# Attention softmax: the sink term of the windowed branch joins the probability row, with the row tiles, the exponential and the normalisation step adapted

A Trainium2 kernel in Tile, reviewed for correctness before it was run.

## The reference

~~~python
import jax
import jax.numpy as jnp
from jax import lax
import numpy as np
D_MODEL = 1024
BATCH = 1
SEQ = 1024
DEPTH = 1
GRID_W = 64
CTX_LEN = 256
HEAD_DIM = 64
A_HEADS = 8
A_KV_HEADS = 2
A_GROUPS = A_HEADS // A_KV_HEADS
B_HEADS = 8
B_KV_HEADS = 2
B_GROUPS = B_HEADS // B_KV_HEADS
WINDOW = 128
BLOCK = 128
ROPE_THETA = 10000.0
D_FF = 2816
CONV_WIDTH = 3
LN_EPS = 1e-5
QK_EPS = 1e-6
N_MOD = 6
DEEPNORM_ALPHA = (2.0 * DEPTH) ** 0.25
DEEPNORM_BETA = (8.0 * DEPTH) ** -0.25
OFF_QA = 0
OFF_KA = OFF_QA + A_HEADS * HEAD_DIM
OFF_VA = OFF_KA + A_KV_HEADS * HEAD_DIM
OFF_QB = OFF_VA + A_KV_HEADS * HEAD_DIM
OFF_KB = OFF_QB + B_HEADS * HEAD_DIM
OFF_VB = OFF_KB + B_KV_HEADS * HEAD_DIM
OFF_GA = OFF_VB + B_KV_HEADS * HEAD_DIM
OFF_GB = OFF_GA + D_MODEL
IN_COLS = OFF_GB + D_MODEL
kernel_name = "hybrid_window_axial_gqa_convffn_dit_layer"
def _layer_norm(x, g, b):
    xf = x.astype(jnp.float32)
    mu = jnp.mean(xf, axis=-1, keepdims=True)
    var = jnp.mean(jnp.square(xf - mu), axis=-1, keepdims=True)
    return ((xf - mu) * lax.rsqrt(var + LN_EPS) * g + b).astype(x.dtype)
def _qk_rms(t, g):
    tf = t.astype(jnp.float32)
    return (tf * lax.rsqrt(jnp.mean(tf * tf, axis=-1, keepdims=True) + QK_EPS) * g).astype(t.dtype)
def _axial_rope_tables(n_tok, dtype):
    pos = jnp.arange(n_tok, dtype=jnp.int32)
    rows = (pos // GRID_W).astype(jnp.float32)
    cols = (pos % GRID_W).astype(jnp.float32)
    n_freq = HEAD_DIM // 4
    inv_freq = ROPE_THETA ** (-jnp.arange(n_freq, dtype=jnp.float32) / n_freq)
    ang_r = rows[:, None, None] * inv_freq
    ang_c = cols[:, None, None] * inv_freq
    return (jnp.cos(ang_r).astype(dtype), jnp.sin(ang_r).astype(dtype),
            jnp.cos(ang_c).astype(dtype), jnp.sin(ang_c).astype(dtype))
def _rotate_half(t, cos, sin):
    t1, t2 = jnp.split(t, 2, axis=-1)
    return jnp.concatenate([t1 * cos - t2 * sin, t2 * cos + t1 * sin], axis=-1)
def _rope_2d(t, tables):
    cos_r, sin_r, cos_c, sin_c = tables
    t_row, t_col = jnp.split(t, 2, axis=-1)
    return jnp.concatenate([_rotate_half(t_row, cos_r, sin_r), _rotate_half(t_col, cos_c, sin_c)], axis=-1)
def _gqa_scores(q, k):
    return jnp.einsum("bqhgd,bkhd->bhgqk", q, k).astype(jnp.float32) * (HEAD_DIM ** -0.5)
def _gqa_values(p, v):
    return jnp.einsum("bhgqk,bkhd->bqhgd", p.astype(v.dtype), v)
def _sink_softmax(scores, sink):
    sink = sink.astype(jnp.float32)[:, :, None, None]
    m = jnp.maximum(jnp.max(scores, axis=-1, keepdims=True), sink)
    e = jnp.exp(scores - m)
    return e / (jnp.sum(e, axis=-1, keepdims=True) + jnp.exp(sink - m))
def _windowed_attention(q, k, v, k_ctx, v_ctx, sink):
    bsz, n_tok = q.shape[:2]
    pad = ((0, 0), (BLOCK, BLOCK), (0, 0), (0, 0))
    k_pad = jnp.pad(k, pad)
    v_pad = jnp.pad(v, pad)
    ctx_mask = jnp.ones((BLOCK, k_ctx.shape[1]), dtype=bool)
    def one_block(i):
        start = i * BLOCK
        q_blk = lax.dynamic_slice_in_dim(q, start, BLOCK, axis=1)
        k_blk = jnp.concatenate([lax.dynamic_slice_in_dim(k_pad, start, 3 * BLOCK, axis=1), k_ctx], axis=1)
        v_blk = jnp.concatenate([lax.dynamic_slice_in_dim(v_pad, start, 3 * BLOCK, axis=1), v_ctx], axis=1)
        q_pos = start + jnp.arange(BLOCK)
        k_pos = start - BLOCK + jnp.arange(3 * BLOCK)
        band = ((jnp.abs(q_pos[:, None] - k_pos[None, :]) <= WINDOW)
                & (k_pos[None, :] >= 0) & (k_pos[None, :] < n_tok))
        mask = jnp.concatenate([band, ctx_mask], axis=1)
        scores = jnp.where(mask, _gqa_scores(q_blk, k_blk), -jnp.inf)
        return _gqa_values(_sink_softmax(scores, sink), v_blk)
    out = lax.map(one_block, jnp.arange(n_tok // BLOCK))
    return jnp.moveaxis(out, 0, 1).reshape(bsz, n_tok, -1)
def _global_attention(q, k_all, v_all):
    bsz, n_tok = q.shape[:2]
    def one_block(i):
        q_blk = lax.dynamic_slice_in_dim(q, i * BLOCK, BLOCK, axis=1)
        p = jax.nn.softmax(_gqa_scores(q_blk, k_all), axis=-1)
        return _gqa_values(p, v_all)
    out = lax.map(one_block, jnp.arange(n_tok // BLOCK))
    return jnp.moveaxis(out, 0, 1).reshape(bsz, n_tok, -1)
def _merge_branches(o_a, o_b, gate_logits, w_branch_a, w_branch_b, w_out):
    g_a, g_b = jnp.split(jax.nn.sigmoid(gate_logits), 2, axis=-1)
    return (g_a * (o_a @ w_branch_a) + g_b * (o_b @ w_branch_b)) @ w_out
def _context_kv(h_c, w_in, b_in, k_norm_g):
    bsz, n_ctx, _ = h_c.shape
    kv_a = (h_c @ w_in[:, OFF_KA:OFF_QB] + b_in[OFF_KA:OFF_QB]).reshape(bsz, n_ctx, 2 * A_KV_HEADS, HEAD_DIM)
    kv_b = (h_c @ w_in[:, OFF_KB:OFF_GA] + b_in[OFF_KB:OFF_GA]).reshape(bsz, n_ctx, 2 * B_KV_HEADS, HEAD_DIM)
    k_a, v_a = jnp.split(kv_a, 2, axis=2)
    k_b, v_b = jnp.split(kv_b, 2, axis=2)
    return (k_a, v_a, _qk_rms(k_b, k_norm_g), v_b)
def _latent_token_mixer(h, kv_ctx, w_in, b_in, sink, q_norm_g, k_norm_g,
                        w_branch_a, w_branch_b, w_out, rope):
    bsz, n_tok, _ = h.shape
    k_a_c, v_a_c, k_b_c, v_b_c = kv_ctx
    proj = h @ w_in + b_in
    def heads(lo, hi, n):
        return proj[..., lo:hi].reshape(bsz, n_tok, n, HEAD_DIM)
    q_a = _rope_2d(heads(OFF_QA, OFF_KA, A_HEADS), rope).reshape(bsz, n_tok, A_KV_HEADS, A_GROUPS, HEAD_DIM)
    k_a = _rope_2d(heads(OFF_KA, OFF_VA, A_KV_HEADS), rope)
    v_a = heads(OFF_VA, OFF_QB, A_KV_HEADS)
    q_b = _rope_2d(_qk_rms(heads(OFF_QB, OFF_KB, B_HEADS), q_norm_g), rope).reshape(
        bsz, n_tok, B_KV_HEADS, B_GROUPS, HEAD_DIM)
    k_b = _rope_2d(_qk_rms(heads(OFF_KB, OFF_VB, B_KV_HEADS), k_norm_g), rope)
    v_b = heads(OFF_VB, OFF_GA, B_KV_HEADS)
    o_a = _windowed_attention(q_a, k_a, v_a, k_a_c, v_a_c, sink.reshape(A_KV_HEADS, A_GROUPS))
    o_b = _global_attention(q_b, jnp.concatenate([k_b, k_b_c], axis=1), jnp.concatenate([v_b, v_b_c], axis=1))
    return _merge_branches(o_a, o_b, proj[..., OFF_GA:], w_branch_a, w_branch_b, w_out)
def _context_token_mixer(h_c, kv_ctx, w_in, b_in, sink, q_norm_g, w_branch_a, w_branch_b, w_out):
    bsz, n_ctx, _ = h_c.shape
    k_a_c, v_a_c, k_b_c, v_b_c = kv_ctx
    q_a = (h_c @ w_in[:, OFF_QA:OFF_KA] + b_in[OFF_QA:OFF_KA]).reshape(bsz, n_ctx, A_KV_HEADS, A_GROUPS, HEAD_DIM)
    q_b = _qk_rms((h_c @ w_in[:, OFF_QB:OFF_KB] + b_in[OFF_QB:OFF_KB]).reshape(bsz, n_ctx, B_HEADS, HEAD_DIM),
                  q_norm_g).reshape(bsz, n_ctx, B_KV_HEADS, B_GROUPS, HEAD_DIM)
    gate_logits = h_c @ w_in[:, OFF_GA:] + b_in[OFF_GA:]
    o_a = _gqa_values(_sink_softmax(_gqa_scores(q_a, k_a_c), sink.reshape(A_KV_HEADS, A_GROUPS)), v_a_c)
    o_b = _gqa_values(jax.nn.softmax(_gqa_scores(q_b, k_b_c), axis=-1), v_b_c)
    return _merge_branches(o_a.reshape(bsz, n_ctx, -1), o_b.reshape(bsz, n_ctx, -1), gate_logits,
                           w_branch_a, w_branch_b, w_out)
def _conv_ffn(h, w_up, conv_w, conv_b, w_down):
    u = h @ w_up
    half = CONV_WIDTH // 2
    u = lax.conv_general_dilated(u, conv_w[:, None, :], window_strides=(1,), padding=((half, half),),
                                 dimension_numbers=("NWC", "WIO", "NWC"),
                                 feature_group_count=u.shape[-1]) + conv_b
    gate, val = jnp.split(u, 2, axis=-1)
    return (jax.nn.silu(gate) * val) @ w_down
def setup_inputs(seed: int = 0) -> dict:
    key = jax.random.key(seed)
    ks = jax.random.split(key, 24)
    f32 = jnp.float32
    def normal(k, shape, scale):
        return jax.random.normal(k, shape, f32) * scale
    L = DEPTH
    return {
        "x": normal(ks[0], (BATCH, SEQ, D_MODEL), 1.0),
        "c": normal(ks[1], (BATCH, D_MODEL), 1.0),
        "ctx": normal(ks[2], (BATCH, CTX_LEN, D_MODEL), 1.0),
        "c_ctx": normal(ks[3], (D_MODEL,), 1.0),
        "w_mod": normal(ks[4], (L, D_MODEL, N_MOD * D_MODEL), 0.5 * D_MODEL ** -0.5),
        "b_mod": normal(ks[5], (L, N_MOD * D_MODEL), 0.02),
        "w_in": normal(ks[6], (L, D_MODEL, IN_COLS), D_MODEL ** -0.5),
        "b_in": normal(ks[7], (L, IN_COLS), 0.02),
        "attn_sink": normal(ks[8], (L, A_HEADS), 0.5),
        "q_norm_g": 1.0 + normal(ks[9], (L, HEAD_DIM), 0.05),
        "k_norm_g": 1.0 + normal(ks[10], (L, HEAD_DIM), 0.05),
        "w_branch_a": normal(ks[11], (L, A_HEADS * HEAD_DIM, D_MODEL), (A_HEADS * HEAD_DIM) ** -0.5),
        "w_branch_b": normal(ks[12], (L, B_HEADS * HEAD_DIM, D_MODEL), (B_HEADS * HEAD_DIM) ** -0.5),
        "w_out": normal(ks[13], (L, D_MODEL, D_MODEL), DEEPNORM_BETA * D_MODEL ** -0.5),
        "ln1_g": 1.0 + normal(ks[14], (L, D_MODEL), 0.05),
        "ln1_b": normal(ks[15], (L, D_MODEL), 0.02),
        "w_up": normal(ks[16], (L, D_MODEL, 2 * D_FF), D_MODEL ** -0.5),
        "conv_w": normal(ks[17], (L, CONV_WIDTH, 2 * D_FF), CONV_WIDTH ** -0.5),
        "conv_b": normal(ks[18], (L, 2 * D_FF), 0.02),
        "w_down": normal(ks[19], (L, D_FF, D_MODEL), DEEPNORM_BETA * D_FF ** -0.5),
        "ln2_g": 1.0 + normal(ks[20], (L, D_MODEL), 0.05),
        "ln2_b": normal(ks[21], (L, D_MODEL), 0.02),
    }
def reference(x, c, ctx, c_ctx, w_mod, b_mod, w_in, b_in, attn_sink, q_norm_g, k_norm_g,
              w_branch_a, w_branch_b, w_out, ln1_g, ln1_b, w_up, conv_w, conv_b, w_down,
              ln2_g, ln2_b):
    n_tok = x.shape[1]
    rope = _axial_rope_tables(n_tok, x.dtype)
    for l in range(DEPTH):
        last = l == DEPTH - 1
        mod = jax.nn.silu(c) @ w_mod[l] + b_mod[l]
        shift1, scale1, gate1, shift2, scale2, gate2 = jnp.split(mod[:, None, :], N_MOD, axis=-1)
        n_mod_c = 2 if last else N_MOD
        mod_c = jax.nn.silu(c_ctx) @ w_mod[l, :, :n_mod_c * D_MODEL] + b_mod[l, :n_mod_c * D_MODEL]
        mods_c = jnp.split(mod_c, n_mod_c)
        h_c = ctx * (1.0 + mods_c[1]) + mods_c[0]
        kv_ctx = _context_kv(h_c, w_in[l], b_in[l], k_norm_g[l])
        h = x * (1.0 + scale1) + shift1
        y = _latent_token_mixer(h, kv_ctx, w_in[l], b_in[l], attn_sink[l], q_norm_g[l], k_norm_g[l],
                                w_branch_a[l], w_branch_b[l], w_out[l], rope)
        x = _layer_norm(DEEPNORM_ALPHA * x + gate1 * y, ln1_g[l], ln1_b[l])
        h = x * (1.0 + scale2) + shift2
        y = _conv_ffn(h, w_up[l], conv_w[l], conv_b[l], w_down[l])
        x = _layer_norm(DEEPNORM_ALPHA * x + gate2 * y, ln2_g[l], ln2_b[l])
        if not last:
            y_c = _context_token_mixer(h_c, kv_ctx, w_in[l], b_in[l], attn_sink[l], q_norm_g[l],
                                       w_branch_a[l], w_branch_b[l], w_out[l])
            ctx = _layer_norm(DEEPNORM_ALPHA * ctx + mods_c[2] * y_c, ln1_g[l], ln1_b[l])
            h_c = ctx * (1.0 + mods_c[4]) + mods_c[3]
            y_c = _conv_ffn(h_c, w_up[l], conv_w[l], conv_b[l], w_down[l])
            ctx = _layer_norm(DEEPNORM_ALPHA * ctx + mods_c[5] * y_c, ln2_g[l], ln2_b[l])
    return x
_drawn_inputs = setup_inputs
def setup_inputs(seed=0):
    import zlib
    import numpy as np
    out = dict(_drawn_inputs(seed))
    spreads = {}
    factors = {'ctx': 8.0,
     'c_ctx': 4.175,
     'b_mod': 6.204,
     'b_in': 8.0,
     'attn_sink': 8.0,
     'q_norm_g': 8.0,
     'k_norm_g': 8.0,
     'w_branch_a': 3.036,
     'ln1_b': 2.857,
     'conv_b': 8.0,
     'ln2_b': 2.756}
    for name, (base, spread) in spreads.items():
        noise = np.random.default_rng([zlib.crc32(name.encode()), seed]).standard_normal(out[name].shape)
        drawn = base * np.exp(spread * noise) if base else spread * noise
        out[name] = jnp.asarray(drawn.astype(out[name].dtype))
    for name, factor in factors.items():
        out[name] = (out[name] * factor).astype(out[name].dtype)
    return out
~~~

## The kernel before

This version passed the check below.

Parts that the change does not touch are left out, as marked.

~~~python
from contextlib import ExitStack
import concourse.bass as bass
import concourse.tile as tile
from concourse import mybir
from concourse._compat import with_exitstack
F32 = mybir.dt.float32
R32 = mybir.dt.float32r
AF = mybir.ActivationFunctionType
ALU = mybir.AluOpType
AX = mybir.AxisListType
P = 128
D = 1024
T = 1024
NC = 256
KT = 8
NT = 8
HD = 64
NK = T + NC
FF = 2816
NF = FF // P
GRID = 64
LN_EPS = 1e-5
QK_EPS = 1e-6
ALPHA = 2.0 ** 0.25
HALF = 512
FBIG = 3.0e38
POOL_LO = (3,), (2, 6)
PLAG = 1, 2
VL = 1
NXT = 17
LAG = 3, 3
FILL = (18, 25), (25, 31)
XPOS = 2
SPAN = 0.8, 0.85
# ... lines 35 to 38 left out
NCL = 3
LN2_S = slice(0, 512), slice(512, 768), slice(768, 1024)
S1 = 0, 1
KVB = 2
GORD = 3, 4, 4, 1, 4
PWB = 5
DAH = 3
D3AT = (7, 5), (7, 9), (4, 1), (4, 4), (4, 7), (4, 10), (5, 2)
NXS = 5
RAWB = 3
OTP = (0, 0),
OTO = (0, 0), (0, 1), (1, 0), (1, 1)
OTK = 4
PSU = 6, 7, 2, 3, 4, 5, 0, 1
PSO = 4, 5, 0, 1, 7, 6, 2, 3
UE = "vector", "vector", "vector", "vector", "vector", "gpsimd", "gpsimd"
LN2_P = 2, 2, 2
GAP = 1
NWARM = 28
WRING = 4
LN1_S = slice(0, 512), slice(512, 768), slice(768, 1024)
VOFF = 0.0
VSPAN = 1.0
VSC = 0, 1
DNS = {u0 + 2 * n + (u0 == 20): (n, j0, j1) for u0, j0, j1 in ((16, 0, 4), (20, 4, 8), (24, 8, 11)) for n in range(3)}
# ... lines 64 to 70 left out
):
    nc = tc.nc
    PSUM = bass.MemoryType.PSUM
# ... lines 74 to 85 left out
    const = ctx.enter_context(tc.tile_pool(name="const", bufs=1, side="left"))
    def ctile(shape, dt, name):
        return const.tile(shape, dt, tag=name, name=name)
# ... lines 89 to 93 left out
    negsink = ctile([P, 8], F32, "negsink")
    sinkb = ctile([P, 8], F32, "sinkb")
    bgc = ctile([P, 16], F32, "bgc")
    ln1c = ctile([P, 16], F32, "ln1c")
# ... lines 98 to 108 left out
    dpool = ctx.enter_context(tc.tile_pool(name="dpool", bufs=1, space=bass.MemoryType.DRAM))
    NH = NF // 2
    td = [dpool.tile([P, 4, HALF], F32, tag=f"td{j}", name=f"td{j}") for j in range(NH)]
    g2d = [dpool.tile([P, T], F32, tag=f"g2{j}", name=f"g2d{j}") for j in range(NH)]
    zd = [dpool.tile([P, T], F32, tag=f"zd{f}", name=f"zd{f}") for f in range(KT)]
    sgd = [dpool.tile([P, T], F32, tag=f"sg{f}", name=f"sgd{f}") for f in range(2 * KT)]
    hp = tc.alloc_tile_pool(name="hp", bufs=1, side="left", reuse_waits="tile")
    hfree = [(hp, f"H{n}") for n in range(19)]
    hslot = {}
    def ht(name, shape=(P, T), dt=F32):
        hslot[name] = pool, tag = hfree.pop(0)
        return pool.tile(list(shape), dt, tag=tag, name=name, bufs=1)
# ... lines 121 to 123 left out
    qp = tc.alloc_tile_pool(name="qp", bufs=1, side="right", reuse_waits="tile")
    maskr = qp.tile([P, 2, P], R32, tag="mask", name="maskr")
    ph1 = tc.alloc_tile_pool(name="ph1", bufs=1, side="right", reuse_waits="tile")
    ps1 = tc.alloc_tile_pool(name="ps1", bufs=8, space=PSUM, reuse_waits="tile")
    def acc_tile(name, dt=F32):
        return ps1.tile([P, 512], dt, tag="acc", name=name)
    ropet = ht("ropet", (P, 2, NT, HD))
    ropec, ropes = ropet[:, 0], ropet[:, 1]
    gcol = ph1.tile([P, 2, HD], F32, tag="gcol", name="gcol")
    def pw(name, shape=(P, 512), dt=F32):
        return ph1.tile(list(shape), dt, tag="pw", name=name, bufs=PWB)
    def raw(name):
        return ph1.tile([P, 512], F32, tag="raw", name=name, bufs=RAWB)
    def wsplit(wr, nm, le="vector"):
        wh = ph1.tile([P, 512], R32, tag="wp", name=f"wh{nm}", bufs=8)
        wl = ph1.tile([P, 512], R32, tag="wp", name=f"wl{nm}", bufs=8)
        split(wr, wh, wl, nc.scalar, getattr(nc, le))
        return wh, wl
    def bias_tile(src, nm):
        b = ph1.tile([P, 512], F32, tag="bias", name=nm, bufs=2)
        nc.sync.dma_start(b, src.partition_broadcast(P))
        return b
    hTp = tc.alloc_tile_pool(name="hTp", bufs=1, side="right", reuse_waits="tile")
    sc, scc = ht("sc"), ht("scc")
    rows = {}
    def spread_load(src, n, engs):
        rows[n] = ht(f"row{n}")
        hput(f"row{n}")
        for m, eng in enumerate(engs):
            w = P // len(engs)
# ... lines 154 to 156 left out
    def tmp(name):
        t = ht(name)
        hput(name)
        return t
    def mod(w, row, bias, o):
        nc.vector.tensor_tensor_reduce(out=w, in0=w, in1=row, scale=1.0, scalar=bias, op0=ALU.mult, op1=ALU.add,
                                       accum_out=o)
    hT = []
    Q = {}
# ... lines 166 to 189 left out
    def modulate(k):
        last = k + 1 == KT
        if k:
            if not last:
                w0.append([ph1.tile([P, 512], R32, tag="wp", name=f"w{a}qb{k + 1}", bufs=8) for a in "hl"])
# ... lines 195 to 197 left out
        hh = hTp.tile([P, T], R32, tag="hT", name=f"hh{k}", bufs=16)
        hl = hTp.tile([P, T], R32, tag="hT", name=f"hl{k}", bufs=16)
# ... lines 200 to 206 left out
        if k == 0:
            product(1, 0)
            w = [ph1.tile([P, 512], R32, tag="wp", name=f"w{a}qb0", bufs=8) for a in "hl"]
# ... lines 210 to 226 left out
    E = mybir.EngineType
# ... lines 228 to 265 left out
    def constants():
# ... lines 267 to 272 left out
        nc.sync.dma_start(mtmp[:, 0:2 * P], mask_in)
        nc.sync.dma_start(sinkb, sink.partition_broadcast(P))
        nc.sync.dma_start(ln1c, ln1)
        nc.sync.dma_start(ln2c, ln2)
    def prepare():
        nc.vector.tensor_scalar(out=gcol[:, 0], in0=gcol[:, 0], scalar1=0.125, scalar2=None, op0=ALU.mult)
        nc.vector.tensor_copy(maskr.rearrange("p a b -> p (a b)"), mtmp[:, 0:2 * P])
        nc.vector.tensor_copy(identr, ident)
        nc.vector.tensor_scalar(out=negsink, in0=sinkb, scalar1=-1.0, scalar2=None, op0=ALU.mult)
    def bc(ap, H):
        return ap.unsqueeze(1).to_broadcast([P, H, HD])
# ... lines 284 to 304 left out
    def rms_scale(x3, H, nm, sq, ss=None, late=False):
        if not late:
            rms_square(x3, sq)
        if ss is None:
            ss = ph1.tile([P, 8], F32, tag="ss", name=f"ss{nm}", bufs=4)[:, 0:H]
# ... lines 310 to 329 left out
    def qpost(br, t):
# ... lines 331 to 337 left out
        def s1():
            st["tb"] = ph1.tile([P, 2, HD], F32, tag="tb", name=f"tbq{t}", bufs=4)
# ... lines 340 to 356 left out
    KL, KC, VT = [], [], []
    def kv_alloc():
        KL.extend(ht(f"KL{h}", dt=R32) for h in range(4))
        KC.append(ht("KC", (P, 4, NC), R32))
        VT.extend(ht(f"VT{t}", (P, 2, 4, P), R32) for t in range(5))
    def kv_post(t, kv):
        st = {}
        kb = kv[:, 128:256].rearrange("p (h d) -> p h d", d=HD)
        def s1():
# ... lines 366 to 370 left out
            st["ss"] = rms_scale(kb, 2, f"k{t}", tp[3])
            if t < NT:
                st["tb"] = ph1.tile([P, 2, HD], F32, tag="tb", name=f"tbk{t}", bufs=4)
                gfold(st["tb"], 1, t, nc.vector)
                rope(nc.vector, kv[:, 0:128], kv[:, 0:128], 2, ropec[:, t], ropes[:, t], f"ka{t}", tp[0], tp[1])
            nc.gpsimd.tensor_tensor(out=vt[:, :, HD:P], in0=v3, in1=vt[:, :, 0:HD].bitcast(F32), op=ALU.subtract)
        def s2():
            rms_apply(kb, 2, st["ss"])
            tp = st["tp"]
            if t < NT:
                tb = st["tb"]
                rope(nc.vector, kv[:, 128:256], kv[:, 128:256], 2, tb[:, 0], tb[:, 1], f"kb{t}", tp[2], tp[3])
            else:
                nc.gpsimd.tensor_tensor(out=kb, in0=kb, in1=bc(gcol[:, 1], 2), op=ALU.mult)
            st["ks"] = ks = pw(f"ks{t}", (P, 4, P), R32)
            k3 = kv[:, 0:256].rearrange("p (h d) -> p h d", d=HD)
            split(k3, ks[:, :, 0:HD], ks[:, :, HD:P], nc.vector, nc.vector)
        def s3():
            ks = st["ks"]
            tr = acc_tile(f"ktr{t}", R32).rearrange("p (h q) -> p h q", h=4)
            for h in range(4):
                nc.tensor.transpose(tr[:, h], ks[:, h], identr)
            if t < NT:
                for h in range(4):
                    (nc.vector.tensor_copy if t == NT - 1 else nc.scalar.copy)(KL[h][:, t * P:(t + 1) * P], tr[:, h])
            else:
                nc.scalar.copy(KC[0][:, :, (t - NT) * P:(t - NT + 1) * P], tr)
        return [s1] + [lambda: None] * GAP + [s2, s3]
    class Unit:
        def __init__(self, br, i, g):
            self.br, self.i, self.g = br, i, g
            self.id = f"{br}_{i}_{g}"
            if br == 1:
                self.k0, self.w, self.nc_ = 0, T, 2
                self.kt = list(range(10))
            else:
                w = [j for j in (i - 1, i, i + 1) if 0 <= j < NT]
                self.k0, self.w, self.nc_ = w[0] * P, len(w) * P, 1
                self.kt = w + [8, 9]
            self.pc = {}
        def qprep(self, mk=None):
            nm = self.id
            q3 = qtile(self.br, self.i)[:, self.g * 256:(self.g + 1) * 256].rearrange("p (h d) -> p h d", d=HD)
            qs = qp.tile([P, 4, P], R32, tag="qs", name=f"qs{nm}", bufs=1)
            split(q3, qs[:, :, 0:HD], qs[:, :, HD:P], nc.gpsimd, nc.gpsimd)
            tr = (mk or pt_tile)(f"qtr{nm}", R32)
            for h in range(4):
                nc.tensor.transpose(tr[:, h * P:(h + 1) * P], qs[:, h], identr)
            q1 = qp.tile([P, 512], R32, tag="q1", name=f"q1{nm}", bufs=2)
            q2 = qp.tile([P, 512], R32, tag="q2", name=f"q2{nm}", bufs=2)
            nc.scalar.copy(q1, tr)
            nc.sync.dma_start(q2[0:HD].bitcast(F32), q1[HD:P].bitcast(F32))
            nc.sync.dma_start(q2[HD:P].bitcast(F32), q1[0:HD].bitcast(F32))
            self.q = q1, q2
        def qk(self, o, h, ks, stop=True):
            hs = slice(h * P, (h + 1) * P)
            nc.tensor.matmul(o, self.q[0][:, hs], ks, start=True, stop=False)
            nc.tensor.matmul(o, self.q[1][:, hs], ks, start=False, stop=stop)
        def begin(self):
            self.nm = small(f"nm_{self.id}", (P, 4))
            self.sm = small(f"sm_{self.id}", (P, 4))
            self.other = negsink[:, self.g * 4:self.g * 4 + 4]
        def qscale(self, t):
            return t[:, self.i, self.g * 4:self.g * 4 + 4]
        def lat(self, h):
            kh = self.br * 2 + self.g
            s = None if self.w == 256 and h in S1 else s_tile(f"s{self.id}_{h}")
            if s is None:
                s = pt_tile(f"s{self.id}_{h}")
                self.qk(s[:, 0:256], h, KL[kh][:, self.k0:self.k0 + 256], False)
                if self.i == 0:
                    nc.tensor.matmul(s[:, 128:256], identr, maskr[:, 1], start=False, stop=True)
                else:
                    nc.tensor.matmul(s[:, 0:128], identr, maskr[:, 0], start=False, stop=True)
                self.qk(s[:, 256:512], h, KC[0][:, kh])
                o = s
            elif self.br == 1:
                for c in (0, 512):
                    self.qk(s[:, c:c + 512], h, KL[kh][:, c:c + 512])
                o = s
            else:
                w = self.w
                l = s[:, 512 - w:512]
                self.qk(l, h, KL[kh][:, self.k0:self.k0 + w], False)
                if w == 384:
                    nc.tensor.matmul(l.rearrange("p (a b) -> p a b", b=P)[:, 0::2, :], identr, maskr,
                                     start=False, stop=True)
                elif self.i == 0:
                    nc.tensor.matmul(l[:, 128:256], identr, maskr[:, 1], start=False, stop=True)
                else:
                    nc.tensor.matmul(l[:, 0:128], identr, maskr[:, 0], start=False, stop=True)
                self.qk(s[:, 512:512 + NC], h, KC[0][:, kh])
                o = s[:, 512 - w:512 + NC]
            hs = slice(h, h + 1)
            if self.br:
                p = self.pc[h]
                row, out = p, p[:, 0:T]
            else:
                if h % 2 == 0:
                    self.pair = p_tile(f"p{self.id}_{h}").rearrange("p (a b) -> p a b", a=2)
                out = row = self.pair[:, h % 2, 0:self.w + NC]
            nc.vector.tensor_scalar(out=out, in0=o, scalar1=self.qscale(nqs)[:, hs] if self.br else -1.0,
                                    scalar2=self.other[:, hs], op0=ALU.mult, op1=ALU.min, accum_out=self.nm[:, hs])
            nc.scalar.activation(row, row, AF.Exp, bias=self.nm[:, hs], scale=-1.0, accum_out=self.sm[:, hs])
            self.pc[h] = row
        def cxp(self, h0):
            kh = self.br * 2 + self.g
            s = pt_tile(f"sx{self.id}_{h0}")
            for n, h in enumerate((h0, h0 + 1)):
                self.qk(s[:, n * NC:(n + 1) * NC], h, KC[0][:, kh])
            for n, h in enumerate((h0, h0 + 1)):
                hs = slice(h, h + 1)
                self.pc[h] = p = p_tile(f"p{self.id}_{h}")
                nc.vector.tensor_scalar(out=p[:, T:NK], in0=s[:, n * NC:(n + 1) * NC], scalar1=self.qscale(nqs)[:, hs],
                                        scalar2=FBIG, op0=ALU.mult, op1=ALU.min, accum_out=self.other[:, hs])
        def norm(self):
            hc = slice(self.g * 4, self.g * 4 + 4)
            f = small(f"f_{self.id}", (P, 4))
            nc.vector.tensor_tensor(out=f, in0=self.nm, in1=sinkb[:, hc], op=ALU.add)
            nc.scalar.activation(f, f, AF.Exp)
            nc.vector.tensor_tensor(out=self.sm, in0=self.sm, in1=f, op=ALU.add)
            nc.vector.reciprocal(self.sm, self.sm)
        def rows(self):
            tr = pt_tile(f"str{self.id}")
            nc.tensor.transpose(tr[0:4, 0:P], self.sm, ident)
            self.rb = att.tile([P, 2, P], F32, tag="rb", name=f"rb{self.id}", bufs=2)
            row = self.rb[0:4, 0]
            if self.br:
                nc.vector.reciprocal(row, tr[0:4, 0:P])
            else:
                nc.scalar.copy(row, tr[0:4, 0:P])
            dn = dpool.tile([4, P], F32, tag=f"dn{self.id}", name=f"dn{self.id}")
            tokens.append(f"dn{self.id}")
            nc.sync.dma_start(dn, row)
            for a in range(2):
                nc.sync.dma_start(self.rb[a * HD:(a + 1) * HD],
                                  dn.rearrange("(b a) q -> a b q", a=2)[a].partition_broadcast(HD))
        def score_steps(self):
            steps = [lambda h=h: self.lat(h) for h in range(4)]
            if not self.br:
                return steps + [self.norm]
            steps.insert(2, lambda: self.cxp(2))
            return steps
        def context(self):
            self.begin()
            if self.br:
                self.other = small(f"nmc_{self.id}", (P, 4))
                self.cxp(0)
        def pslice(self, h, n):
            return self.pc[h][:, n * P:(n + 1) * P]
        def value_steps(self):
            nm, kt = self.id, self.kt
            vh = self.br * 2 + self.g
            last = self.id == f"1_{NT - 1}_1"
            parts = {}
            def tr_step(n):
                tr = pt_tile(f"ptr{nm}_{n}")
                for h in range(4):
                    nc.tensor.transpose(tr[:, h * P:(h + 1) * P], self.pslice(h, n), ident)
                hi = att.tile([P, 512], R32, tag="pth", name=f"pth{nm}_{n}", bufs=4)
                lo = att.tile([P, 512], R32, tag="ptl", name=f"ptl{nm}_{n}", bufs=4)
                pooled = n in POOL_LO[self.br] and not last
                if pooled:
                    rw = side_tile()
                    nc.scalar.copy(rw, tr)
                    split(rw, hi, lo, nc.gpsimd, nc.gpsimd)
                else:
                    nc.scalar.copy(hi, tr)
                    nc.vector.tensor_tensor(out=lo, in0=tr, in1=hi.bitcast(F32), op=ALU.subtract)
                parts[n] = hi, lo
                return pooled
            def av_step(n):
                first = self.left == len(kt)
                self.left -= 1
                if first:
                    self.av = ps2.tile([P, 512], F32, tag="av", name=f"av{nm}")
                hi, lo = parts.pop(n)
                v = VT[kt[n] // 2][:, kt[n] % 2, vh]
                nc.tensor.matmul(self.av, v, hi, start=first, stop=False)
                nc.tensor.matmul(self.av, v, lo, start=False, stop=self.left == 0)
            def out_step():
                av = self.av
                avs = side_tile()
                nc.scalar.copy(avs, av)
                up = att.tile([HD, 512], F32, tag="up", name=f"up{nm}", bufs=1)
                nc.gpsimd.tensor_scalar(out=up, in0=avs[HD:P], scalar1=1.0, scalar2=0.0, op0=ALU.mult, op1=ALU.add)
                ot = att.tile([P, 2, P], F32, tag="ot", name=f"ot{nm}", bufs=1)
                oe = nc.gpsimd if self.br and not last else nc.vector
                for h in range(2):
                    oe.tensor_tensor(out=ot[h * HD:(h + 1) * HD],
                                     in0=avs[0:HD].rearrange("p (a b q) -> p a b q", b=2, q=P)[:, :, h],
                                     in1=up.rearrange("p (a b q) -> p a b q", b=2, q=P)[:, :, h], op=ALU.add)
                nc.gpsimd.tensor_tensor(out=ot, in0=ot, in1=self.rb, op=ALU.mult)
                hf = self.i // 4
                qs = slice((self.i % 4) * P, (self.i % 4 + 1) * P)
                split(ot, otile(self.br, hf, 0, self.g)[:, :, qs], otile(self.br, hf, 1, self.g)[:, :, qs],
                      nc.gpsimd, nc.gpsimd)
            def step(ns):
                pooled = [tr_step(n) for n in ns]
                for n, pl in zip(ns, pooled):
                    clk[0] += 1
                    avq.append((self, n, clk[0] + LAG[self.br] + (PLAG[self.br] if pl else 0)))
                    av_issue()
            self.left = len(kt)
            self.av_step, self.out_step = av_step, out_step
            g = 1 + self.br
            steps = [lambda n=n: step(range(n, n + g)) for n in range(0, len(kt), g)]
            steps.insert(3 if self.br else 2 if self.i else len(steps), self.rows)
            return steps
    tokens = []
    sd = {}
    def wd_sums(n, j0, j1):
        def a(r, c):
            return w_dn[c * NH + j0:c * NH + j1][:, :, 4 * r:4 * r + 4].rearrange("n p f q -> p n (f q)")
        def put(key, src, *more):
            tag = tokens.pop()
            t = dpool.tile([P, j1 - j0, HALF], F32, tag=tag, name=f"sd{key}_{j0}")
            for j in range(j0, j1):
                sd[key, j] = t[:, j - j0]
# ... lines 590 to 605 left out
    def fetch_raw():
        while raws[0] < len(rawq) and raws[0] - raws[1] < RAWB:
# ... lines 608 to 617 left out
            if NT in tiles:
                cx = ph1.tile([P, NC], F32, tag="cx", name=f"cx{k}", bufs=2)
                nc.sync.dma_start(cx, ctxT[k])
            rawt[key] = wr, cx
    def prefetch(gi, k):
# ... lines 623 to 637 left out
        if cx is not None:
            nc.scalar.activation(cx, cx, AF.Identity, bias=modx[:, k:k + 1], scale=modx[:, 8 + k:9 + k])
            c = [ph1.tile([P, NC], R32, tag="ch", name=f"c{a}{k}", bufs=4) for a in "hl"]
# ... lines 641 to 648 left out
    def fetch():
        n = len(fetched)
        if n < total:
            pool, tag = wring[n % WRING]
            w = pool.tile([P, T], F32, tag=tag, name=f"wml{n}", bufs=1)
            nc.sync.dma_start(w, wmodT[late[n][0]])
            fetched.append(w)
    def mods(us):
        span[0] += us
        while done[0] < min(int(total * span[0] / span[1] + 0.01), total):
            col, row, o = late[done[0]]
            fetch()
            mod(fetched[done[0]], row, bmc[:, col:col + 1], o)
            done[0] += 1
            if done[0] == total:
# ... lines 664 to 667 left out
    def gate(f, hf):
# ... lines 669 to 674 left out
        if done[0] < total:
            if hf == 0:
                pool, tag = sring[f % 2]
                sgp[0] = pool.tile([P, 2, HALF], F32, tag=tag, name=f"sg{f}", bufs=1)
            sg = sgp[0][:, hf]
        else:
            sg = ph1.tile([P, HALF], F32, tag="sg", name=f"sg{f}_{hf}", bufs=2)
# ... lines 682 to 689 left out
    def side_step():
        turn[0] += 1
        n = 0 if slow[0] and turn[0] % 2 else 1
        run = flight + queue[:n]
        del queue[:n]
        flight.clear()
        for t in run:
            t.pop(0)()
            if t:
                flight.append(t)
    order = []
    for gi, n in zip((2, 3, 0, 1, None), GORD):
        order += [("g", gates.pop(0)) for _ in range(n)]
        if gi is not None:
            order += [(gi, k) for k in range(KT)]
    rawq += [(gi, k, a) for gi, k in order for a in ((0, 1) if gi == "g" else (0,))]
    fetch_raw()
    for _ in range(WRING // 2):
        fetch()
    constants()
    bias_qa = bias_tile(b_qa, "bias_qa")
    ahead = [2 if gi in (0, 2, 3) else 4 for gi, _ in order]
    span[1] = sum(6 * KT if gi == "g" else 1.5 * len(groups[gi][2])
                  for gi, _ in order[:order.index((0, KT - 1)) + 1])
    nxt = 0
    for n, (gi, k) in enumerate(order):
        if (gi, k) == (0, 0):
            loads.close()
            bias_kv = bias_tile(b_kv, "bias_kv")
        if gi != "g":
            fetch_raw()
        while nxt < len(order) and sum(ahead[n:nxt + 1]) <= 8:
            prefetch(*order[nxt])
            nxt += 1
        if gi == "g":
            for hf in (0, 1):
                last = gate(k, hf)
                mods(3 * KT)
                if not turn[0]:
                    prepare()
                    nc.vector.tensor_scalar(out=bias_qa, in0=bias_qa, scalar1=0.125, scalar2=None, op0=ALU.mult)
                side_step()
                if hf == 0:
                    fetch_raw()
            continue
        nm, src, tiles = groups[gi]
        if k == 0:
            acc = {t: acc_tile(f"acc{nm}{t}") for t in tiles}
            slow[0] = gi > 1
        w, c = ready.pop((gi, k))
        for t in tiles:
            if t < NT:
                s = slice(t * P, (t + 1) * P)
                a = hT[k][0][:, s], hT[k][1][:, s]
            else:
                s = slice((t - NT) * P, (t - NT + 1) * P)
                a = c[0][:, s], c[1][:, s]
            mm3(acc[t], a, w, k == 0, k == KT - 1)
        mods(1.5 * len(tiles))
        if k == KT - 1:
            for t in sorted(tiles, key=lambda t: (t < NT, t)):
                if gi < 2:
                    kv = ph1.tile([P, 512], F32, tag="kv", name=f"kv{t}", bufs=KVB)
                    nc.vector.tensor_tensor(out=kv, in0=acc[t], in1=bias_kv, op=ALU.add)
                    queue.append(kv_post(t, kv))
                else:
                    q_evac(0, t, acc[t], bias_qa)
                    queue.append(qpost(0, t))
            if gi == 0:
                queue += [[lambda u=u: units[u].qprep(acc_tile)] for u in (0, 1)]
        elif not slow[0] or k % 2:
            side_step()
    while queue or flight:
        side_step()
    hput("ropet")
    zero = ph1.tile([P, 4], F32, tag="zero", name="zero")
    nc.vector.tensor_scalar(out=zero, in0=last[:, 0:4], scalar1=-(2.0 ** 100), scalar2=None, op0=ALU.min)
    nc.scalar.activation(zero, zero, AF.Exp)
    nc.gpsimd.tensor_tensor(out=sinkb[:, 0:4], in0=sinkb[:, 0:4], in1=zero, op=ALU.add)
    hTp.release()
    ph1.release()
    ps1.release()
    opool = tc.alloc_tile_pool(name="opool", bufs=1, side="left", reuse_waits="tile")
    O = {}
    def otile(br, hf, hl, g):
        key = br, hf, hl, g
        if key not in O:
            O[key] = opool.tile([P, 2, HALF], R32, tag="O", name="O%d%d%d%d" % key, bufs=12)
        return O[key]
    att = tc.alloc_tile_pool(name="att", bufs=1, side="right", reuse_waits="tile")
    ps2 = tc.alloc_tile_pool(name="ps2", bufs=1, space=PSUM, reuse_waits="tile")
    def pt_tile(name, dt=F32):
        return ps2.tile([P, 512], dt, tag="pt", name=name, bufs=3)
    def s_tile(name):
        return ps2.tile([P, T], F32, tag="s", name=name, bufs=2)
    def s_half(name):
        return s_tile(name)[:, 0:HALF]
    def p_tile(name):
        return att.tile([P, NK], F32, tag="p", name=name, bufs=8)
    side = ht("side", (P, 2, 512))
    turn = [0]
    def side_tile():
        turn[0] ^= 1
        return side[:, turn[0]]
    def small(name, shape):
        return att.tile(list(shape), F32, tag=name.split("_")[0], name=name,
                        bufs=4)
    avq = []
    clk = [0]
    def av_issue(flush=False):
        while avq:
            u = avq[0][0]
            c = [e for e in avq if e[0] is u and (flush or e[2] <= clk[0])]
            if not c:
                return
            e = min(c, key=lambda e: e[2])
            avq.remove(e)
            u.av_step(e[1])
            if u.left == 0:
                u.out_step()
    bT = {}
    def branch_steps(br, wsrc, halves, wpool, engs, f2s=range(4)):
        steps = []
        w = {}
        def ld(f, key):
            l = wpool.tile([P, 4, P], R32, tag="wlo", name=f"lwb{br}_{key}", bufs=1)
            r = wpool.tile([P, 4, P], F32, tag="wraw", name=f"rwb{br}_{key}", bufs=1)
            nc.sync.dma_start(r, wsrc[f // 2][:, (f % 2) * 4:(f % 2) * 4 + 4])
            h = wpool.tile([P, 4, P], R32, tag="whl", name=f"hwb{br}_{key}", bufs=2)
            split(r, h, l, *engs)
            w[f] = h, l
        def grp(f, hf, mk):
            if (br, f) not in bT:
                bT[br, f] = ht(f"bT{br}_{f}")
            b = bT[br, f][:, hf * HALF:(hf + 1) * HALF]
            nc.sync.dma_start(b, sgd[br * KT + f][:, hf * HALF:(hf + 1) * HALF])
            wh, wl = w[f]
            ps = mk(f"b{br}_{f}_{hf}")
            for j in range(4):
                a = O[br, hf, 0, j // 2][:, j % 2], O[br, hf, 1, j // 2][:, j % 2]
                mm3(ps, (wh[:, j], wl[:, j]), a, j == 0, j == 3)
            nc.vector.tensor_tensor(out=b, in0=ps, in1=b, op=ALU.mult)
        fs = [f for f2 in f2s for f in (2 * f2, 2 * f2 + 1)]
        steps.append(lambda: [ld(f, f"{f}_{halves[0]}") for f in fs[:2]])
        for n, f in enumerate(fs):
            for hf in halves:
                mk = s_half if br and f % 2 and hf else pt_tile
                steps.append(lambda f=f, hf=hf, mk=mk: grp(f, hf, mk))
            if n + 2 < len(fs):
                steps.append(lambda f=fs[n + 2]: ld(f, f"{f}_{halves[0]}"))
        return steps
    def done(br, i, g):
        if g and i % 2:
            hput(f"Q{br}_{i - 1}")
        if g and i == NT - 1:
            hput(f"KL{br * 2}", f"KL{br * 2 + 1}")
    fill = []
    nu = len(units)
    vq = []
    for u in range(nu + 1):
        vs, fs = [], []
        while vq and (vq[0] <= u - VL or vq[0] >= 16 or u >= 17):
            vs += units[vq.pop(0)].value_steps()
        ss = []
        if u < nu:
            ss = units[u].score_steps()
            if u + 2 < nu:
                ss.append(units[u + 2].qprep)
        if u == 31:
            first = branch_steps(1, w_b, (0, 1), att, (nc.gpsimd, nc.gpsimd), (0,))
            first[0]()
        for hf, (u0, u1) in enumerate(FILL):
            if u == u0:
                fill += branch_steps(0, w_a, (hf,), att, (nc.gpsimd, nc.gpsimd))
                ends = [n * (u1 - u0) / len(fill) for n in range(len(fill))]
            if u0 <= u < u1:
                fs = [fill.pop(0) for e in ends if u - u0 <= e < u - u0 + 1]
        if u < nu:
            ss = [units[u].context] + ss
        seq = []
        for lst, of, sp in ((ss, 0.0, SPAN[u >= 17]), (vs, VOFF, VSPAN), (fs, 0.0, 1.0)):
            for n, st_ in enumerate(lst):
                seq.append((of + sp * (n + 0.5) / len(lst), st_))
        for _, st_ in sorted(seq, key=lambda e: e[0]):
            st_()
        if u in DNS:
            wd_sums(*DNS[u])
        if u < nu:
            vq.append(u)
            done(units[u].br, units[u].i, units[u].g)
    av_issue(True)
    nc.sync.dma_start(cvw, conv)
    nc.sync.dma_start(cvb, convb)
    hput("KC", "side", *[f"VT{t}" for t in range(5)])
    def weight(src, nm, n=8, tag="w", he=None, le=None, rtag="raw"):
        if rtag:
            r = post.tile([P, 8, P], F32, tag=rtag, name=f"r{nm}", bufs=3)[:, 0:n]
# ... lines 887 to 892 left out
        else:
            pool = wq if tag == "w" else post
            h, l = (pool.tile([P, 8, P], R32, tag=tag, name=f"{a}{nm}", bufs=4)[:, 0:n] for a in "hl")
# ... lines 896 to 903 left out
    ps2.release()
    att.release()
    qp.release()
    za = tc.alloc_tile_pool(name="za", bufs=1, side="right", reuse_waits="tile")
    wq = tc.alloc_tile_pool(name="wq", bufs=1, side="right", reuse_waits="tile")
    ps3 = tc.alloc_tile_pool(name="ps3", bufs=1, space=PSUM, reuse_waits="tile")
    hfree += [(za, f"Z{n}") for n in range(16)]
    def tm(name, dt=F32, w=T):
        return post.tile([P, w], dt, tag="m", name=name, bufs=4)
    def big(name):
        return ps3.tile([P, T], F32, tag="big", name=name, bufs=3)
    def sml(name, w=512):
        return ps3.tile([P, w], F32, tag="sml", name=name, bufs=2)
# ... lines 917 to 971 left out
    post = tc.alloc_tile_pool(name="post", bufs=1, side="left", reuse_waits="tile")
# ... lines 973 to 977 left out
    def tiny(name):
        return post.tile([P, 8], F32, tag="tiny", name=name, bufs=6)
# ... lines 980 to 1013 left out
    def ln_steps(zs, zq, s, nm, emit, first, gap, gap1, gap2, each, pm=2, order=range(KT)):
# ... lines 1015 to 1036 left out
        def cast():
# ... lines 1038 to 1042 left out
            mean = post.tile([P, HALF], F32, tag="mrs", name=f"mb{nm}", bufs=2)[:, 0:w]
# ... lines 1044 to 1126 left out
    def ring(name, shape, dt=R32, which=None):
        pool, tag = ((wq, "w"), (post, "wd"))[npair[0] % 2 if which is None else which]
        npair[0] += which is None
        return pool.tile(list(shape), dt, tag=tag, name=name, bufs=4)
    def wring(src, nm, n=8, le=None, which=None):
        r = post.tile([P, 8, P], F32, tag="raw", name=f"r{nm}", bufs=3)[:, 0:n]
# ... lines 1133 to 1178 left out
    def dload(p, k, mk):
# ... lines 1180 to 1183 left out
        r = pool.tile([P, 2, HALF], F32, tag=tag, name=f"rd{p}_{k}", bufs=bufs)
# ... lines 1185 to 1241 left out
    def conv_in(j, gv):
        if gv == 0:
            hslot[f"c0_{j}"] = pool, tag = cs[j % 2]
            t = pool.tile([P, T], F32, tag=tag, name=f"c0_{j}", bufs=1)
# ... lines 1246 to 1273 left out
    MAN = {mybir.EngineType.DVE, mybir.EngineType.Activation, mybir.EngineType.Pool}
# ... lines 1275 to 1302 left out
    ps3 = tc.alloc_tile_pool(name="ps3u", bufs=1, space=PSUM, reuse_waits="tile")
    ubanks = list(PSU)
    def bank(name):
        n = ubanks.pop(0)
        ubanks.append(n)
        return ps3.tile([P, HALF], F32, tag=f"u{n}", name=name)
    for n in range(8):
        ps3.tile([P, HALF], F32, tag=f"u{n}", name=f"u{n}")
    def wload(j):
        wraw[j] = [post.tile([P, 8, P], F32, tag="raw", name=f"ru{gv}_{j}", bufs=3) for gv in (0, 1)]
# ... lines 1313 to 1325 left out
    def pairs(j, *names):
        for n in names:
# ... lines 1328 to 1331 left out
            t = wtile[j, n] = pool.tile([P, 2, HALF], R32, tag=tag, name=f"w{n}_{j}", bufs=4)
# ... lines 1333 to 1342 left out
    def up_tile(j):
# ... lines 1344 to 1348 left out
        tg = pool.tile([P, T], F32, tag=tag, name=f"tg{j}", bufs=1)
# ... lines 1350 to 1402 left out
    ps4 = tc.alloc_tile_pool(name="ps4", bufs=1, space=PSUM, reuse_waits="tile")
    banks = list(PSO)
    def sml(name, w=512):
        n = banks.pop(0)
        banks.append(n)
        return ps4.tile([P, w], F32, tag=f"r{n}", name=name)
    for n in range(8):
        ps4.tile([P, 512], F32, tag=f"r{n}", name=f"r{n}")
# ... lines 1411 to 1414 left out
    def product(p):
        tags = sides[nside[0] % 2]
        nside[0] += 1
        acc = [ps4.tile([P, HALF], F32, tag=f"r{n}", name=f"p{p}_{f}") for f, n in enumerate(tags)]
# ... lines 1419 to 1433 left out
    nmod = post.tile([P, 8], F32, tag="nmod", name="nmod")
# ... lines 1435 to 1496 left out
    def pst(n, name):
        return ps4.tile([P, HALF], F32, tag=f"r{n}", name=name)
# ... lines 1499 to 1503 left out
    zero4 = post.tile([P, 8], F32, tag="zero4", name="zero4")
# ... lines 1505 to 1556 left out
    sv = [post.tile([P, 2 * nt], F32, tag=f"{n}l", name=f"{n}l") for n in ("mv", "m2", "rs")]
# ... lines 1558 to 1587 left out
def _arrange(i):
# ... lines 1589 to 1603 left out
    def tiles(w):
        k, n = w.shape
        return w.reshape(k // P, P, n // P, P).transpose(2, 1, 0, 3)
    def pair(w):
        t = tiles(w)
        return t.reshape(4, 2, P, 4, P).transpose(0, 2, 1, 3, 4).reshape(4, P, 8, P)
# ... lines 1610 to 1623 left out
    a = dict(
        xT=A(x.T).reshape(KT, P, T),
        ctxT=A(ctx.T).reshape(KT, P, NC),
        c_row=A(np.asarray(i["c"])[0]),
        cc_row=A(np.asarray(i["c_ctx"])),
# ... lines 1629 to 1640 left out
        kg=A(np.asarray(i["k_norm_g"])[0]),
        w_a=A(pair(np.asarray(i["w_branch_a"])[0])),
        w_b=A(pair(np.asarray(i["w_branch_b"])[0])),
        w_out=A(tiles(np.asarray(i["w_out"])[0])),
        ln1=A(np.concatenate([col(np.asarray(i["ln1_g"])[0]), col(np.asarray(i["ln1_b"])[0])], 1)),
# ... lines 1646 to 1665 left out
def kernel(**inputs):
# ... lines 1667 to 1672 left out
    for name, a in _arrange(inputs).items():
        arrays[f"in_{name}_dram"] = a
        args[name] = nc.dram_tensor(f"in_{name}_dram", a.shape, _mybir.dt.from_np(a.dtype), kind="ExternalInput").ap()
    out = nc.dram_tensor("out_0_dram", (KT, P, T), _mybir.dt.float32, kind="ExternalOutput").ap()
# ... lines 1677 to 1681 left out
~~~

## The change

The windowed branch needs exp(sink − m) added to each softmax denominator. Three small instructions per unit used to compute it in `norm`. The change stores the negated sink as one more column behind each score row, so the existing Exp instruction turns it into exp(sink − m) and its accumulator adds it to the sum. The probability tile grows by two columns to hold one sink column for each of the two packed heads, and `norm` shrinks to a reciprocal.

~~~diff
--- before.py
+++ after.py
@@ -465,11 +465,14 @@
             if self.br:
                 p = self.pc[h]
                 row, out = p, p[:, 0:T]
             else:
+                n = self.w + NC
                 if h % 2 == 0:
                     self.pair = p_tile(f"p{self.id}_{h}").rearrange("p (a b) -> p a b", a=2)
-                out = row = self.pair[:, h % 2, 0:self.w + NC]
+                    nc.gpsimd.tensor_scalar(out=self.pair[:, :, n], in0=self.other[:, h:h + 2], scalar1=1.0,
+                                            scalar2=0.0, op0=ALU.mult, op1=ALU.add)
+                row, out = (self.pair[:, h % 2, 0:m] for m in (n + 1, n))
             nc.vector.tensor_scalar(out=out, in0=o, scalar1=self.qscale(nqs)[:, hs] if self.br else -1.0,
                                     scalar2=self.other[:, hs], op0=ALU.mult, op1=ALU.min, accum_out=self.nm[:, hs])
             nc.scalar.activation(row, row, AF.Exp, bias=self.nm[:, hs], scale=-1.0, accum_out=self.sm[:, hs])
             self.pc[h] = row
@@ -483,13 +486,8 @@
                 self.pc[h] = p = p_tile(f"p{self.id}_{h}")
                 nc.vector.tensor_scalar(out=p[:, T:NK], in0=s[:, n * NC:(n + 1) * NC], scalar1=self.qscale(nqs)[:, hs],
                                         scalar2=FBIG, op0=ALU.mult, op1=ALU.min, accum_out=self.other[:, hs])
         def norm(self):
-            hc = slice(self.g * 4, self.g * 4 + 4)
-            f = small(f"f_{self.id}", (P, 4))
-            nc.vector.tensor_tensor(out=f, in0=self.nm, in1=sinkb[:, hc], op=ALU.add)
-            nc.scalar.activation(f, f, AF.Exp)
-            nc.vector.tensor_tensor(out=self.sm, in0=self.sm, in1=f, op=ALU.add)
             nc.vector.reciprocal(self.sm, self.sm)
         def rows(self):
             tr = pt_tile(f"str{self.id}")
             nc.tensor.transpose(tr[0:4, 0:P], self.sm, ident)
@@ -784,9 +782,9 @@
         return ps2.tile([P, T], F32, tag="s", name=name, bufs=2)
     def s_half(name):
         return s_tile(name)[:, 0:HALF]
     def p_tile(name):
-        return att.tile([P, NK], F32, tag="p", name=name, bufs=8)
+        return att.tile([P, NK + 2], F32, tag="p", name=name, bufs=8)
     side = ht("side", (P, 2, 512))
     turn = [0]
     def side_tile():
         turn[0] ^= 1
~~~

## The check

The check is the build for the chip, then a run in the instruction-level simulator with its race detector on. The run must end, and the outputs must be finite and agree with the reference within bounds. The ways it can end:

A. it passes
B. a data race: two accesses to the same memory (SBUF, PSUM or DRAM) that nothing orders, a PSUM bank conflict among them
C. a semaphore race: a wait that different increments can meet, or an increment or clear that is not ordered with a wait and can change what the wait sees
D. deadlock or hang: instructions wait on each other for ever, whether the build finds the cycle, the simulator stops, or the run times out
E. NaN or inf turns up in an output or on the way
F. wrong values: finite, but they differ from the reference by more than the check allows
G. a read of memory that was never written or still holds another tile's data, or an access out of bounds
H. the build refuses the kernel: no space, an operand or instruction that the hardware rules do not allow, or a check of the builder such as low-precision accumulation
I. the chip stops the program with an error

## The review, before the run

**Windowed branch, values.** The DVE instruction leaves −s in `out` and min(−s, −sink) = −m in `self.nm`. `scalar2` must be the seed of the min and not a clamp, because the earlier version passed with the same form. Exp with `scale=-1.0` and `bias=self.nm` turns a stored −sink into exp(sink − m). The Trainium skill ("ScalarE activation tables") says the accumulator output sums the fp32 results along the free dim, so `self.sm` becomes the full denominator. Dropping `f` from `norm` is right.

**Windowed branch, shapes.** The tile is 1282 wide, so `a=2` gives b = 641. The widest row has n = 384 + 256 = 640, and its sink column is index 640, the last legal one. Edge blocks have n = 512. `self.pair[:, :, n]` is [P, 2] with step 641 and matches `self.other[:, h:h + 2]`. Both columns are written at even `h`, so the odd head finds its own filled. `pslice` never reaches column n.

**Order and slots.** The Pool write is now the first write of each windowed `p` tile, at the same place in the code. Tiles of the tag therefore take their slots in the same order, and each wait is on earlier work. Pool write to ACT read is an ordinary tracked dependency. No new cycle or race appears. `sinkb` loses its late reader, so its last Pool add is now a harmless dead write.

**SBUF space.** Eight `p` slots grow from 5120 to 5128 bytes, or 5152 with 32-byte padding, which adds at most 256 bytes. The four `f` slots go, which gives back up to 128. The visible pools of this phase sum to about 209,400 bytes plus the constants, against the roughly 208 KiB (212,992) usable on the Trainium skill's "SBUF — State Buffer" page. That is tight. Not all constants are shown, so a small risk remains.

**Global branch (least trust).** `p_tile` serves both branches, and its width changed for both. In `cxp` the global branch does `self.pc[h] = p = p_tile(...)` and writes `p[:, T:NK]`, columns 1024 to 1279. In `lat` it takes `row, out = p, p[:, 0:T]`, and the DVE writes columns 0 to 1023.

`row` is the whole tile. That was exactly NK = 1280 columns before and is 1282 now. Nothing in the global branch writes columns 1280 and 1281. The unchanged line `nc.scalar.activation(row, row, AF.Exp, ... accum_out=self.sm[:, hs])` reads all 1282 and adds the two extra results to the denominator.

**What those columns hold.** The global units come after 16 windowed units, which make 32 pair tiles in eight slots. Flat columns 1280 and 1281 are `pair[:, 1, 639]` and `pair[:, 1, 640]`, written by every three-block unit. Those units make 24 of the 32 tiles, so by rotation every slot has held one. The first global Exp therefore reads bytes that still belong to an earlier tile, and the simulator refuses that read.

Had the read been allowed, the leftovers would be probabilities in [0, 1]. They would add exp(−p − m), with m in the hundreds because both norm gains are about 8. That is close to zero, so a comparison of values alone could miss it. Memory never written would be NaN and would poison the sum, but the earlier windowed units make stale data the likelier content.

The cure is to bound the row in the global branch, `row = p[:, 0:NK]`, or to return a slice of that width from `cxp`.

Chances: A 4%, B 1%, C 1%, D 2%, E 7%, F 2%, G 76%, H 6%, I 1%.

Forecast: G.

## The result

The version read memory that it had not written, or went out of bounds.

~~~text
RuntimeError: Attempt to read data for sbuf tensor p1_0_0_0_4960 (id: 806) accessed memory that's potentially conflicting with
  - p0_6_0_0_4478 (line 786, id: 729)
~~~

## The repair

A later version passed the same check. Against the failing version:

~~~diff
--- before.py
+++ after.py
@@ -463,33 +463,33 @@
                 o = s[:, 512 - w:512 + NC]
             hs = slice(h, h + 1)
             if self.br:
                 p = self.pc[h]
                 row, out = p, p[:, 0:T]
             else:
                 n = self.w + NC
                 if h % 2 == 0:
                     self.pair = p_tile(f"p{self.id}_{h}").rearrange("p (a b) -> p a b", a=2)
-                    nc.gpsimd.tensor_scalar(out=self.pair[:, :, n], in0=self.other[:, h:h + 2], scalar1=1.0,
+                    nc.gpsimd.tensor_scalar(out=self.pair[:, :, n], in0=sinkb[:, self.g * 4 + h:self.g * 4 + h + 2], scalar1=-1.0,
                                             scalar2=0.0, op0=ALU.mult, op1=ALU.add)
                 row, out = (self.pair[:, h % 2, 0:m] for m in (n + 1, n))
             nc.vector.tensor_scalar(out=out, in0=o, scalar1=self.qscale(nqs)[:, hs] if self.br else -1.0,
                                     scalar2=self.other[:, hs], op0=ALU.mult, op1=ALU.min, accum_out=self.nm[:, hs])
             nc.scalar.activation(row, row, AF.Exp, bias=self.nm[:, hs], scale=-1.0, accum_out=self.sm[:, hs])
             self.pc[h] = row
         def cxp(self, h0):
             kh = self.br * 2 + self.g
             s = pt_tile(f"sx{self.id}_{h0}")
             for n, h in enumerate((h0, h0 + 1)):
                 self.qk(s[:, n * NC:(n + 1) * NC], h, KC[0][:, kh])
             for n, h in enumerate((h0, h0 + 1)):
                 hs = slice(h, h + 1)
-                self.pc[h] = p = p_tile(f"p{self.id}_{h}")
+                self.pc[h] = p = p_tile(f"p{self.id}_{h}")[:, 0:NK]
                 nc.vector.tensor_scalar(out=p[:, T:NK], in0=s[:, n * NC:(n + 1) * NC], scalar1=self.qscale(nqs)[:, hs],
                                         scalar2=FBIG, op0=ALU.mult, op1=ALU.min, accum_out=self.other[:, hs])
         def norm(self):
             nc.vector.reciprocal(self.sm, self.sm)
         def rows(self):
             tr = pt_tile(f"str{self.id}")
             nc.tensor.transpose(tr[0:4, 0:P], self.sm, ident)
             self.rb = att.tile([P, 2, P], F32, tag="rb", name=f"rb{self.id}", bufs=2)
             row = self.rb[0:4, 0]
~~~

## Which parts matter

Each of these was run through the same check:

- only the part of the repair at lines 472 to 472 (from `nc.gpsimd.tensor_scalar(out=self.pair[:, :, n], in0=self.other[:, h:h `) of the failing version: read memory that it had not written, or went out of bounds, as before
- only the part of the repair at lines 486 to 486 (from `self.pc[h] = p = p_tile(f"p{self.id}_{h}")`) of the failing version: passed the check

## Why

**The fault.** `p_tile` serves both branches, and its width went from `NK` to `NK + 2`, that is from 1280 to 1282 columns. The windowed branch needed the width: 1282 splits into two rows of 641, so a row of 640 columns has room for its sink column. The global branch kept lines that relied on the tile being exactly 1280 wide.

In `cxp` the global branch keeps the whole tile, `self.pc[h] = p = p_tile(f"p{self.id}_{h}")`, and writes `p[:, T:NK]`, columns 1024 to 1279. In `lat` it takes `row, out = p, p[:, 0:T]`, and the Vector instruction fills columns 0 to 1023. Nothing writes columns 1280 and 1281.

The next instruction is `nc.scalar.activation(row, row, AF.Exp, ...)`. Its input is `row`, all 1282 columns, so it reads two columns that this tile never wrote.

**How the message comes about.** The names carry the unit. `p1_0_0_0` is branch 1, block 0, group 0, head 0: a global tile. `p0_6_0_0` is branch 0, block 6, group 0, head 0: a windowed pair tile.

Each windowed unit makes two pair tiles, at heads 0 and 2. If `units` runs block by block with both groups in each block (its definition is left out), unit 0_6_0 is index 12. Its first pair tile is then number 24, counting from 0. The sixteen windowed units make tiles 0 to 31, so the first global tile is number 32. With `bufs=8` in plain rotation, 24 and 32 share a slot, which matches the two names.

Block 6 has three key blocks, so n = 384 + 256 = 640. The second head's row starts at flat column 641, so its columns 639 and 640 are flat columns 1280 and 1281. The old tile wrote both, and the new tile had not overwritten them. The simulator refuses most reads of bytes that still belong to an earlier tile.

**The repair.** The part that matters is `self.pc[h] = p = p_tile(f"p{self.id}_{h}")[:, 0:NK]`. Run alone, it passed. It makes `p`, and so `row`, 1280 columns again, and the Exp reads only what the two Vector instructions wrote.

This is a cure and does not merely quiet the check. The accumulator output of an ACTIVATE sums its results along the free dim (the Trainium skill, "ScalarE activation tables"). The failing version would therefore have added two foreign terms to `self.sm`, the global denominator. The repaired row has none.

The part at line 472 has nothing to do with the fault. Run alone, it failed as before. It reads `sinkb` with scale -1.0 in place of `self.other`. For the windowed branch `self.other` is a slice of `negsink`, which `prepare` computes as -1.0 times `sinkb`, and the later Pool add to `sinkb` adds exp of an enormous negative number. The sink column holds the same value either way. The line does give that Pool add a later reader again, which the check did not need.

The single-part pass also shows that the wider tile fits, that the extra column works in the windowed branch and that the shorter `norm` gives acceptable values.

**Not settled.** The message names no columns; 1280 and 1281 follow from the code. Whether the outputs would have left their bounds had the read been allowed was not run.

## On a chip

By the code, a chip would read whatever the slot held in columns 1280 and 1281 and add two foreign exponentials to every global softmax denominator, and nothing in the kernel would flag it. The first leftovers are windowed probabilities p in [0, 1], which contribute exp(−p − m): negligible when the row maximum m is large, but a visible error when m is small or negative. The size on these inputs was not run.

## The review in hindsight

The review named both the fault and the letter. The deciding step was to follow the widened helper into its other caller: "`p_tile` serves both branches, and its width changed for both", then "`row` is the whole tile. That was exactly NK = 1280 columns before and is 1282 now."

It then worked out who had last owned those columns. It mapped flat columns 1280 and 1281 to `pair[:, 1, 639]` and `pair[:, 1, 640]` and argued that three-block units had filled every slot by rotation. That count is what separated stale bytes from never-written ones. The tool named just such a pair: a tile of windowed block 6 under the first global tile.

The second of its two proposed cures, "return a slice of that width from `cxp`", is the part of the repair that passed alone. Its remaining worry, SBUF space, was closed by the same run, which kept the wider tiles. No real flaw shows.

## What to carry to other kernels

When a shared tile helper changes its shape, visit every caller and look for uses of the bare tile that meant "exactly the old width". Compare the columns written with the columns read, instruction by instruction, in the callers the change left alone as well. An instruction with an accumulator output turns each surplus column it reads into a term of what it accumulates, so give such operands an explicit bound.
